# A change to a kernel

A Trainium2 kernel in Tile for eight cores. Each change is traced through the code before it is run; then its result is given, and at the end why.

## The inputs

From the reference program:

~~~python
D_MODEL = 1024
BATCH = 1
SEQ = 2048
DEPTH = 1
MIX_WIDTH = D_MODEL
HG_HEADS = 4
HG_DK = 128
HG_DV = 128
HG_KEY_WIDTH = HG_HEADS * HG_DK
HG_VAL_WIDTH = HG_HEADS * HG_DV
HG_CHUNK = 64
ATT_HEADS = 8
ATT_KV_HEADS = 2
ATT_GROUP = ATT_HEADS // ATT_KV_HEADS
ATT_HD = 64
ATT_Q_WIDTH = ATT_HEADS * ATT_HD
ATT_KV_WIDTH = ATT_KV_HEADS * ATT_HD
WINDOW = 128
ATT_BLOCK = 128
HG_COLS = 2 * HG_KEY_WIDTH + 2 * HG_VAL_WIDTH
ATT_COLS = ATT_Q_WIDTH + 2 * ATT_KV_WIDTH
IN_COLS = HG_COLS + ATT_COLS
D_FF = 2816
CONV_W = 3
EPS = 1e-6
kernel_name = "hymba_hgrn2_swa_sink_convffn"
_drawn_inputs = setup_float32
def setup_float32(seed: int = 0) -> dict:
    key = jax.random.key(0)
    ks = jax.random.split(key, 16)
    f32 = jnp.float32
    nrm = lambda k, shape, s: jax.random.normal(k, shape, f32) * s
    return {
        "x": jax.random.normal(ks[0], (BATCH, SEQ, D_MODEL), f32),
        "norm_mix_w": 1.0 + nrm(ks[1], (DEPTH, D_MODEL), 0.02),
        "w_in": nrm(ks[2], (DEPTH, D_MODEL, IN_COLS), D_MODEL ** -0.5),
        "b_attn": nrm(ks[3], (DEPTH, ATT_COLS), 0.02),
        "lb_logits": nrm(ks[4], (DEPTH + 1, HG_KEY_WIDTH), 0.1),
        "hg_norm_w": 1.0 + nrm(ks[5], (DEPTH, HG_DV), 0.02),
        "sinks": nrm(ks[6], (DEPTH, ATT_HEADS), 0.5),
        "w_out": nrm(ks[7], (DEPTH, MIX_WIDTH, D_MODEL), MIX_WIDTH ** -0.5),
        "norm_ffn_w": 1.0 + nrm(ks[8], (DEPTH, D_MODEL), 0.02),
        "w_gate": nrm(ks[9], (DEPTH, D_MODEL, D_FF), D_MODEL ** -0.5),
        "w_up": nrm(ks[10], (DEPTH, D_MODEL, D_FF), D_MODEL ** -0.5),
        "conv_w": nrm(ks[11], (DEPTH, CONV_W, D_FF), CONV_W ** -0.5),
        "conv_b": nrm(ks[12], (DEPTH, D_FF), 0.02),
        "w_down": nrm(ks[13], (DEPTH, D_FF, D_MODEL), D_FF ** -0.5),
        "final_norm_w": 1.0 + nrm(ks[14], (D_MODEL,), 0.02),
    }
def setup_float32(seed=0):
    import zlib
    import numpy as np
    out = dict(_drawn_inputs(seed))
    spreads = {}
    factors = {'norm_mix_w': 2.805,
     'b_attn': 12.252,
     'hg_norm_w': 5.616,
     'sinks': 64.0,
     'norm_ffn_w': 4.266,
     'conv_b': 5.941,
     'final_norm_w': 23.56}
    for name, (base, spread) in spreads.items():
        noise = np.random.default_rng([zlib.crc32(name.encode()), seed]).standard_normal(out[name].shape)
        drawn = base * np.exp(spread * noise) if base else spread * noise
        out[name] = __import__('jax').numpy.asarray(drawn.astype(out[name].dtype))
    for name, factor in factors.items():
        out[name] = (out[name] * factor).astype(out[name].dtype)
    return out
def setup_inputs():
    return {k: jnp.asarray(v).astype(jnp.bfloat16) for k, v in setup_float32(0).items()}
~~~

## The kernel

This version passes the check below.

~~~python
import numpy as np
import concourse.bass as bass
import concourse.tile as tile
from concourse import mybir
from concourse.masks import make_identity
F32 = mybir.dt.float32
BF = mybir.dt.bfloat16
U16 = mybir.dt.uint16
AF = mybir.ActivationFunctionType
OP = mybir.AluOpType
AX = mybir.AxisListType
P = 128
D = 1024
KO = 8
FF = 2816
NFT = 22
EPS = 1e-6
NEG = -1e30
GROUPS = [list(range(8))]
def input_shard_spec():
    return {}
def kernel(tc, ins, outs):
    nc = tc.nc
    from contextlib import ExitStack
    with ExitStack() as es:
        es.enter_context(tc.manual_schedule())
        build(tc, nc, ins, outs, es)
def build(tc, nc, ins, outs, es):
    from contextlib import ExitStack
    out = outs[0]
    x2 = ins["x"][0]
    pid = nc.partition_id()
    V, S, G, T = nc.vector, nc.scalar, nc.gpsimd, nc.tensor
    const = es.enter_context(tc.sbuf_pool(name="const", bufs=1))
    wpool = es.enter_context(tc.sbuf_pool(name="wpool", bufs=1))
    keep = es.enter_context(tc.sbuf_pool(name="keep", bufs=1))
    small = es.enter_context(tc.sbuf_pool(name="small", bufs=1))
    mm = es.enter_context(tc.psum_pool(name="mm", bufs=4))
    tr = es.enter_context(tc.psum_pool(name="tr", bufs=2))
    acc = es.enter_context(tc.psum_pool(name="acc", bufs=1))
    mixes = ExitStack()
    act = mixes.enter_context(tc.sbuf_pool(name="act", bufs=1))
    rot = mixes.enter_context(tc.sbuf_pool(name="rot", bufs=2))
    def mmt(name):
        return mm.tile([P, 512], F32, name=name, tag="mm")
    def trt(name):
        return tr.tile([P, 1024], BF, name=name, tag="tr")
    w_in = ins["w_in"][0].rearrange("(ko p) n -> p ko n", p=P)
    w_out = ins["w_out"][0].rearrange("(k p) n -> p k n", p=P)
    w_gate = ins["w_gate"][0].rearrange("(ko p) n -> p ko n", p=P)
    w_up = ins["w_up"][0].rearrange("(ko p) n -> p ko n", p=P)
    w_down = ins["w_down"][0].rearrange("(kt p) n -> p kt n", p=P)
    paced = []
    def wdma(dst, src, eng=None, depth=2):
        d = (eng or nc.sync).dma_start(dst, src)
        if len(paced) >= depth:
            tc.add_manual_dep(d.ins, paced[-depth].name,
                              mybir.DependencyInfo(mybir.DependencyClass.Sync, mybir.DependencyReason.DATA),
                              reason="pace")
        paced.append(d.ins)
    def wtile(name, tag, k=KO, n=512):
        return wpool.tile([P, k, n], BF, name=name, tag=tag)
    S.preload_act_table_set("natural_log_exp_and_others")
    R_NM, R_BA, R_LB = 0, 8, 14
    parA = const.tile([32, P], BF, name="parA")
    ba = ins["b_attn"][0]
    S.dma_start(parA[R_NM:R_NM + 8, :], ins["norm_mix_w"][0].rearrange("(r p) -> r p", p=P))
    S.dma_start(parA[R_LB:R_LB + 8, :], ins["lb_logits"][:, :].rearrange("l (r p) -> (l r) p", p=P))
    S.dma_start(parA[R_BA:R_BA + 4, :].rearrange("j (c d) -> j c d", c=2), ba[0:512].rearrange("(c j d) -> j c d", c=2, j=4))
    S.dma_start(parA[R_BA + 4:R_BA + 6, :], ba[512:768].rearrange("(r p) -> r p", p=P))
    xt0 = keep.tile([P, D], BF, name="xt0")
    xt1 = keep.tile([P, D], BF, name="xt1")
    xth = rot.tile([P, D], BF, name="xth", tag="pts")
    nc.sync.dma_start(xt0[:], x2[bass.ds(pid * 256, P), :])
    nc.sync.dma_start(xt1[:], x2[bass.ds(pid * 256 + 128, P), :])
    xtiles = [xth, xt0, xt1]
    w_f = wtile("w_f", "s0")
    nc.sync.dma_start(w_f[:, 0:4, :], w_in[:, 0:4, 512:1024])
    nc.sync.dma_start(w_f[:, 4:8, :], w_in[:, 4:8, 512:1024])
    prev = nc.snap((pid + 7) % 8)
    nc.sync.dma_start(xth[:], x2[bass.ds(prev * 256 + 128, P), :])
    ident = const.tile([P, P], BF, name="ident")
    make_identity(nc, ident[:])
    zrow = const.tile([P, 512], BF, name="zrow")
    V.memset(zrow[:], 0.0)
    ones1 = const.tile([1, P], BF, name="ones1")
    V.memset(ones1[:], 1.0)
    epsb = const.tile([P, 1], F32, name="epsb")
    V.memset(epsb[:], EPS)
    tab = np.zeros((8, 16), np.float32)
    for c in range(8):
        tab[c, :8] = (np.arange(8) < c).astype(np.float32)
        tab[c, 8] = 1.0 if c > 0 else 0.0
        tab[c, 9] = 0.0 if c > 0 else NEG
    tabd = nc.inline_tensor(tab, name="coretab")
    ct = const.tile([P, 16], F32, name="ct")
    G.dma_start(ct[:], tabd[bass.ds(pid, 1), :].broadcast_to([P, 16]))
    bv = const.tile([1, P], BF, name="bv")
    G.dma_start(bv[:], ba[640:768].unsqueeze(0))
    sink = const.tile([P, 8], BF, name="sink")
    G.dma_start(sink[:], ins["sinks"][:, :].broadcast_to([P, 8]))
    R_NF, R_CW, R_CB, R_HN = 0, 8, 74, 96
    parB = const.tile([P, P], BF, name="parB")
    G.dma_start(parB[R_NF:R_NF + 8, :], ins["norm_ffn_w"][0].rearrange("(r p) -> r p", p=P))
    G.dma_start(parB[R_CW:R_CW + 66, :], ins["conv_w"][0].rearrange("c (r p) -> (c r) p", p=P))
    G.dma_start(parB[R_CB:R_CB + 22, :], ins["conv_b"][0].rearrange("(r p) -> r p", p=P))
    G.dma_start(parB[R_HN:R_HN + 1, :], ins["hg_norm_w"][:, :])
    seg = const.tile([P, 2, 256], BF, name="seg")
    V.memset(seg[:], 1.0)
    V.memset(seg[:, :, 0:1], 0.0)
    cmask = const.tile([P, 512], BF, name="cmask")
    V.memset(cmask[:], 1.0)
    mb = const.tile([P, 256], BF, name="mb")
    V.memset(mb[:], 0.0)
    G.affine_select(out=mb[:, 0:P], in_=mb[:, 0:P], pattern=[[1, P]], compare_op=OP.is_ge,
                    fill=NEG, base=-1, channel_multiplier=-1)
    G.affine_select(out=mb[:, P:256], in_=mb[:, P:256], pattern=[[-1, P]], compare_op=OP.is_ge,
                    fill=NEG, base=0, channel_multiplier=1)
    G.affine_select(out=cmask[:], in_=cmask[:], pattern=[[0, 4], [1, P]], compare_op=OP.is_ge,
                    fill=0.0, base=0, channel_multiplier=-1)
    scs = []
    for t in range(2):
        sc = act.tile([P, 512], BF, name=f"sc{t}")
        G.memset(sc[:], 0.0)
        scs.append(sc)
    allst = act.tile([P, 8, 520], U16, name="allst")
    va = act.tile([P, 3, 2, 65], BF, name="va")
    V.memset(va[:, :, :, 64:65], 1.0)
    colls = ExitStack()
    cc1 = colls.enter_context(tc.collective(replica_groups=GROUPS, shared_outs=[allst[:]], sems=1))
    w_kv = wtile("w_kv", "h", KO, 256)
    wdma(w_kv[:], w_in[:, :, 2560:2816])
    w_aq = wpool.tile([P, KO, 4, 2, 64], BF, name="w_aq", tag="s3")
    for j in range(4):
        for c in range(2):
            c0 = 2048 + (c * 4 + j) * 64
            wdma(w_aq[:, :, j, c, :], w_in[:, :, c0:c0 + 64], depth=8)
    w_i = wtile("w_i", "s1")
    wdma(w_i[:], w_in[:, :, 1024:1536])
    w_q = wtile("w_q", "s2")
    wdma(w_q[:], w_in[:, :, 0:512])
    w_g = wtile("w_g", "s4")
    wdma(w_g[:], w_in[:, :, 1536:2048])
    wo = [wtile("wo0", "s5", 4, D), wtile("wo1", "s6", 4, D)]
    wdma(wo[1][:], w_out[:, 4:8, :])
    wdma(wo[0][:], w_out[:, 0:4, :])
    wu, wg_ = [], []
    def fchunk(lst, src, name, c, tag):
        n = min(512, FF - c * 512)
        t_ = wtile(f"{name}{c}", tag, KO, n)
        lst.append(t_)
        wdma(t_[:], src[:, :, c * 512:c * 512 + n])
    fchunk(wu, w_up, "u", 0, "s7")
    fchunk(wg_, w_gate, "g", 0, "s8")
    fchunk(wu, w_up, "u", 1, "s9")
    wm = mmt("warm")
    for _ in range(14):
        T.matmul(wm[:], lhsT=zrow[:, 0:P], rhs=zrow[:], start=True, stop=True)
    def rsqrt(dst, ssum, n, tag):
        ln = small.tile([P, dst.shape[1]], F32, name=f"ln_{tag}")
        S.activation(ln[:], ssum, AF.Ln, scale=1.0 / n, bias=epsb[:])
        S.activation(dst, ln[:], AF.Exp, scale=-0.5)
    uT = act.tile([P, KO, 384], BF, name="uT")
    pA_ps = trt("pA_ps")
    T.transpose(pA_ps[:, 0:22], parA[0:22, :], ident[0:22, 0:22])
    pA = const.tile([P, 32], F32, name="pA")
    ssx = {}
    for i in (1, 2, 0):
        ssx[i] = small.tile([P, 1], F32, name=f"ssx{i}")
    invx = {}
    def xstat(i):
        junk = rot.tile([P, D], BF, name="junk", tag="e" if i == 2 else "junkTrue", bufs=None if i == 2 else 1)
        if i == 2:
            V.tensor_tensor_reduce(junk[:], xtiles[i][:], xtiles[i][:], 1.0, 0.0, OP.mult, OP.add, ssx[i][:])
        else:
            S.activation(junk[:], xtiles[i][:], AF.Square, accum_out=ssx[i][:])
        invx[i] = small.tile([P, 1], F32, name=f"invx{i}")
        rsqrt(invx[i][:], ssx[i][:], D, f"x{i}")
    tps = {}
    def xtrans(i):
        xn = rot.tile([P, D], BF, name="xn", tag="xn")
        V.tensor_scalar(xn[:], xtiles[i][:], invx[i][:], None, OP.mult)
        tp = trt("xtp")
        for k in range(KO):
            T.transpose(tp[:, k * P:(k + 1) * P], xn[:, k * P:(k + 1) * P], ident[:])
        tps[i] = tp
    def xevac(i):
        V.tensor_tensor(uT[:, :, i * P:(i + 1) * P], tps[i][:].rearrange("p (k t) -> p k t", k=KO),
                        pA[:, R_NM:R_NM + 8].unsqueeze(2).broadcast_to([P, KO, P]), OP.mult)
    V.tensor_copy(pA[:, 0:22], pA_ps[:, 0:22])
    xstat(1)
    xtrans(1)
    xstat(2)
    xevac(1)
    xtrans(2)
    xevac(2)
    xstat(0)
    S.preload_act_table_set("exp_and_others")
    lbd = small.tile([P, 4], F32, name="lbd")
    V.tensor_tensor(lbd[:], pA[:, R_LB:R_LB + 4], pA[:, R_LB + 4:R_LB + 8], OP.subtract)
    bk8 = small.tile([P, 1], F32, name="bk8")
    V.tensor_scalar(bk8[:], pA[:, R_BA + 4:R_BA + 5], 0.125, None, OP.mult)
    lbt = small.tile([P, 4], F32, name="lbt")
    S.activation(lbt[:], lbd[:], AF.Tanh, scale=0.5)
    cs = small.tile([P, 4], F32, name="cs")
    ncs = small.tile([P, 4], F32, name="ncs")
    omc = small.tile([P, 4], F32, name="omc")
    V.tensor_scalar(cs[:], lbt[:], -0.25, 0.25, OP.mult, OP.add)
    V.tensor_scalar(cs[:], cs[:], 0.5 - 1.4e-5, None, OP.min)
    V.tensor_scalar(ncs[:], cs[:], -1.0, None, OP.mult)
    V.tensor_scalar(omc[:], cs[:], -1.0, 1.0, OP.mult, OP.add)
    uo = slice(128, 384)
    def projT(dst, wt, c0):
        for k in range(KO):
            T.matmul(dst, lhsT=wt[:, k, c0:c0 + P], rhs=uT[:, k, uo], start=(k == 0), stop=(k == KO - 1))
    def projN(ps, wt, c0, n, tok, stop=True):
        for k in range(KO):
            T.matmul(ps, lhsT=uT[:, k, tok], rhs=wt[:, k, c0:c0 + n], start=(k == 0), stop=(stop and k == KO - 1))
    def flat(t_):
        return t_.rearrange("p h t -> p (h t)")
    th = act.tile([P, 4, 256], F32, name="th")
    lf = act.tile([P, 4, 256], F32, name="lf")
    kk = act.tile([P, 4, 256], BF, name="kk")
    bc = act.tile([P, 4, 256], F32, name="bc")
    bcf = flat(bc[:])
    vh = act.tile([P, 2, 512], BF, name="vh")
    qh = act.tile([P, 4, 256], BF, name="qh")
    kT = act.tile([P, 384], BF, name="kT")
    qT = act.tile([P, 4, 256], BF, name="qT")
    gs = act.tile([P, 2, 512], BF, name="gs")
    mixT = act.tile([P, KO, 256], BF, name="mixT")
    kend = act.tile([P, 4, 256], BF, name="kend")
    pay = act.tile([P, 520], U16, name="pay")
    Q16 = act.tile([P, 4, 256], BF, name="Q16")
    K16 = act.tile([P, 4, 256], BF, name="K16")
    K32 = act.tile([P, 4, 256], BF, name="K32")
    qe = act.tile([P, 4, 256], BF, name="qe")
    def f_proj(g):
        ps = mmt("f_ps")
        for hh in range(2):
            projT(ps[:, hh * 256:hh * 256 + 256], w_f, (g * 2 + hh) * P)
        S.activation(th[:, g * 2:g * 2 + 2, :], ps[:].rearrange("p (h t) -> p h t", h=2), AF.Tanh, scale=0.5)
    def decay(h):
        G.tensor_scalar(kk[:, h, :], th[:, h, :], ncs[:, h:h + 1], cs[:, h:h + 1], OP.mult, OP.add)
        S.activation(lf[:, h, :], th[:, h, :], AF.Ln, scale=cs[:, h:h + 1], bias=omc[:, h:h + 1])
    def scan(g):
        V.tensor_tensor_scan(flat(bc[:, g * 2:g * 2 + 2, :]), flat(seg[:]), flat(lf[:, g * 2:g * 2 + 2, :]), 0.0,
                             OP.mult, OP.add)
    def v_proj(t):
        ps = mmt("v_ps")
        projN(ps[:], w_i, 0, 512, slice((t + 1) * P, (t + 2) * P))
        S.copy(vh[:, t, :], ps[:])
    def q_proj(g):
        ps = mmt("q_ps")
        for hh in range(2):
            projT(ps[:, hh * 256:hh * 256 + 256], w_q, (g * 2 + hh) * P)
        V.tensor_scalar(qh[:, g * 2:g * 2 + 2, :], ps[:].rearrange("p (h t) -> p h t", h=2), 128.0 ** -0.5, None, OP.mult)
    def g_proj(t):
        ps = mmt("g_ps")
        projN(ps[:], w_g, 0, 512, slice((t + 1) * P, (t + 2) * P))
        gt = rot.tile([P, 512], BF, name="gt", tag="gt")
        S.activation(gt[:], ps[:], AF.Tanh, scale=0.5)
        V.scalar_tensor_tensor(gs[:, t, :], gt[:], 1.0, ps[:], OP.add, OP.mult)
    def k_proj():
        ps = mmt("k_ps")
        for k in range(KO):
            T.matmul(ps[:, 0:384], lhsT=w_kv[:, k, 0:P], rhs=uT[:, k, :], start=(k == 0), stop=(k == KO - 1))
        V.tensor_scalar(kT[:], ps[:, 0:384], 0.125, bk8[:], OP.mult, OP.add)
    def va_proj():
        ps = mmt("va_ps")
        for i in range(3):
            projN(ps[:, i * P:(i + 1) * P], w_kv, P, P, slice(i * P, (i + 1) * P), stop=False)
            T.matmul(ps[:, i * P:(i + 1) * P], lhsT=ones1[:], rhs=bv[:], start=False, stop=True)
        V.tensor_copy(va[:, :, :, 0:64], ps[:, 0:384].rearrange("p (i c d) -> p i c d", i=3, c=2))
    def aq_proj(g):
        ps = mmt("aq_ps")
        for hh in range(2):
            for k in range(KO):
                T.matmul(ps[:, hh * 256:hh * 256 + 256], lhsT=w_aq[:, k, g * 2 + hh].rearrange("p c d -> p (c d)"),
                         rhs=uT[:, k, uo], start=(k == 0), stop=(k == KO - 1))
        for hh in range(2):
            j = g * 2 + hh
            if hh == 0:
                S.activation(qT[:, j, :], ps[:, hh * 256:hh * 256 + 256], AF.Identity, bias=pA[:, R_BA + j:R_BA + j + 1])
            else:
                V.tensor_scalar(qT[:, j, :], ps[:, hh * 256:hh * 256 + 256], pA[:, R_BA + j:R_BA + j + 1], None, OP.add)
    def kend_exp(g):
        ek = rot.tile([P, 2, 256], BF, name="ek", tag="gt")
        for hh in range(2):
            h = g * 2 + hh
            S.activation(ek[:, hh, :], bc[:, h, :], AF.Exp, scale=-1.0, bias=bc[:, h, 255:256])
        V.tensor_tensor(kend[:, g * 2:g * 2 + 2, :], ek[:], kk[:, g * 2:g * 2 + 2, :], OP.mult)
    kendT = act.tile([P, 1024], BF, name="kendT")
    def kend_T():
        ktp = trt("ktp")
        for h in range(4):
            for t in range(2):
                T.transpose(ktp[:, (h * 2 + t) * P:(h * 2 + t + 1) * P], kend[:, h, t * P:(t + 1) * P], ident[:])
        S.copy(kendT[:, 0:512], ktp[:, 0:512])
        V.tensor_copy(kendT[:, 512:1024], ktp[:, 512:1024])
    def state():
        st_ps = mmt("st_ps")
        for h in range(4):
            for t in range(2):
                T.matmul(st_ps[:, h * P:(h + 1) * P], lhsT=kendT[:, (h * 2 + t) * P:(h * 2 + t + 1) * P],
                         rhs=vh[:, t, h * P:(h + 1) * P], start=(t == 0), stop=(t == 1))
        S.copy(pay[:, 0:512].bitcast(BF), st_ps[:])
    def blk(ap, B):
        return ap.rearrange("p (n b) -> p n b", b=B)
    def ldiff(B):
        bv_ = blk(bcf, B)
        d = rot.tile([P, 1024], F32, name="d", tag="d")
        G.tensor_tensor(blk(d[:], B), bv_, bv_[:, :, B // 2 - 1:B // 2].broadcast_to([P, 1024 // B, B]), OP.subtract)
        return d
    def lexp(d, B):
        e = rot.tile([P, 1024], BF, name="e", tag="e")
        ev, dv, hB = blk(e[:], B), blk(d[:], B), B // 2
        S.activation(ev[:, :, 0:hB], dv[:, :, 0:hB], AF.Exp, scale=-1.0)
        S.activation(ev[:, :, hB:B], dv[:, :, hB:B], AF.Exp)
        return e
    def lmul(e, B, name):
        m = act.tile([P, 4, 256], BF, name=name)
        mv, ev, hB = blk(flat(m[:]), B), blk(e[:], B), B // 2
        V.tensor_tensor(mv[:, :, 0:hB], ev[:, :, 0:hB], blk(flat(kk[:]), B)[:, :, 0:hB], OP.mult)
        V.tensor_tensor(mv[:, :, hB:B], ev[:, :, hB:B], blk(flat(qh[:]), B)[:, :, hB:B], OP.mult)
        return m
    K32v = blk(flat(K32[:]), 32)
    def d16_():
        b16 = blk(bcf, 16)
        d16 = rot.tile([P, 1024], F32, name="d16", tag="d")
        G.tensor_tensor(blk(d16[:], 16), b16, b16[:, :, 7:8].broadcast_to([P, 64, 16]), OP.subtract)
        return d16
    def d32_():
        b32 = blk(bcf, 32)
        dB = rot.tile([P, 32, 16], F32, name="dB", tag="d")
        G.tensor_tensor(dB[:], b32[:, :, 0:16], b32[:, :, 23:24].broadcast_to([P, 32, 16]), OP.subtract)
        return dB
    def leaf_q(d16):
        e = rot.tile([P, 1024], BF, name="eq", tag="e")
        S.activation(e[:], d16[:], AF.Exp)
        V.tensor_tensor(flat(Q16[:]), e[:], flat(qh[:]), OP.mult)
    def leaf_k(d16):
        e = rot.tile([P, 1024], BF, name="ek16", tag="e")
        S.activation(e[:], d16[:], AF.Exp, scale=-1.0)
        V.tensor_tensor(flat(K16[:]), e[:], flat(kk[:]), OP.mult)
    def leaf_32(dB):
        e = rot.tile([P, 32, 16], BF, name="eB", tag="e")
        S.activation(e[:], dB[:], AF.Exp, scale=-1.0)
        V.tensor_tensor(K32v[:, :, 0:16], e[:], blk(flat(kk[:]), 32)[:, :, 0:16], OP.mult)
        V.tensor_copy(K32v[:, :, 16:32], blk(flat(K16[:]), 32)[:, :, 16:32])
    def from_start():
        e = rot.tile([P, 1024], BF, name="eqe", tag="e")
        S.activation(e[:], bcf, AF.Exp)
        V.tensor_tensor(flat(qe[:]), e[:], flat(qh[:]), OP.mult)
    sinkv = sink[:].rearrange("p (c j) -> p c j", c=2)
    ons = [act.tile([P, 8, 64], BF, name=f"on{t}") for t in range(2)]
    att = {}
    mb0 = const.tile([P, 256], BF, name="mb0")
    def a_scores(t, g):
        mbt = mb0 if t == 0 else mb
        mx = small.tile([P, 2, 2], F32, name=f"mx{t}{g}")
        pss = []
        for c in range(2):
            r = slice(c * 64, c * 64 + 64)
            ps = mmt("s_ps")
            T.matmul(ps[:], lhsT=ident[:], rhs=mbt[:].unsqueeze(1).broadcast_to([P, 2, 256]), start=True,
                     stop=False, skip_group_check=True)
            for jj in range(2):
                T.matmul(ps[:, jj * 256:jj * 256 + 256], lhsT=qT[r, g * 2 + jj, t * P:(t + 1) * P],
                         rhs=kT[r, t * P:t * P + 256], start=False, stop=True, skip_group_check=True)
            V.tensor_reduce(mx[:, c, :], ps[:].rearrange("p (h k) -> p h k", h=2), AX.X, OP.max)
            pss.append(ps)
        sk = sinkv[:, :, g * 2:g * 2 + 2]
        nm = small.tile([P, 2, 2], F32, name=f"nm{t}{g}")
        V.tensor_tensor(nm[:], mx[:], sk, OP.max)
        V.tensor_scalar(nm[:], nm[:], -1.0, None, OP.mult)
        es_ = small.tile([P, 2, 2], F32, name=f"es{t}{g}")
        V.tensor_tensor(es_[:], nm[:], sk, OP.add)
        pe_ = rot.tile([P, 2, 2, 256], BF, name="pe", tag="pe")
        for c in range(2):
            for jj in range(2):
                S.activation(pe_[:, c, jj, :], pss[c][:, jj * 256:jj * 256 + 256], AF.Exp, bias=nm[:, c, jj:jj + 1])
        S.activation(es_[:], es_[:], AF.Exp)
        att[t, g] = (pe_, es_)
    def a_out(t, g):
        pe_, es_ = att[t, g]
        ptp = trt("ptp")
        for c in range(2):
            for jj in range(2):
                for kb in range(2):
                    i = (c * 2 + jj) * 2 + kb
                    T.transpose(ptp[:, i * P:(i + 1) * P], pe_[:, c, jj, kb * P:(kb + 1) * P], ident[:])
        pts = rot.tile([P, 1024], BF, name="pts", tag="pts")
        S.copy(pts[:, 0:512], ptp[:, 0:512])
        V.tensor_copy(pts[:, 512:1024], ptp[:, 512:1024])
        att[t, g] = (pts, es_)
    def a_pv(t, g):
        pts, es_ = att[t, g]
        po = acc.tile([P, 2, 2, 65], F32, name="po", tag=f"o_ps{g}")
        for c in range(2):
            for jj in range(2):
                for kb in range(2):
                    i = (c * 2 + jj) * 2 + kb
                    T.matmul(po[:, c, jj, :], lhsT=pts[:, i * P:(i + 1) * P], rhs=va[:, t + kb, c, :], start=(kb == 0),
                             stop=(kb == 1), skip_group_check=True)
        sm = small.tile([P, 2, 2, 1], F32, name=f"sm{t}{g}")
        V.tensor_tensor(sm[:], po[:, :, :, 64:65], es_[:].unsqueeze(3), OP.add)
        V.reciprocal(sm[:], sm[:])
        V.tensor_tensor(ons[t][:].rearrange("p (c j) d -> p c j d", c=2)[:, :, g * 2:g * 2 + 2, :], po[:, :, :, 0:64],
                        sm[:].broadcast_to([P, 2, 2, 64]), OP.mult)
    def a_fin(t):
        tp = trt("otp")
        onf = ons[t][:].rearrange("p h d -> p (h d)")
        for k in range(4):
            T.transpose(tp[:, k * P:(k + 1) * P], onf[:, k * P:(k + 1) * P], ident[:])
        S.copy(mixT[:, 4:8, t * P:(t + 1) * P], tp[:, 0:512].rearrange("p (j t) -> p j t", j=4))
    def h_scores(t):
        ps = mmt("sc_ps")
        T.matmul(ps[:], lhsT=zrow[:, 0:P], rhs=zrow[:], start=True, stop=False, skip_group_check=True)
        for h in range(4):
            o = h * P
            tb = t * P
            T.matmul(ps[0:64, o + 64:o + P], lhsT=m128[:, h, tb:tb + 64], rhs=m128[:, h, tb + 64:tb + P],
                     start=False, stop=False, skip_group_check=True)
            for j in range(2):
                s0 = 64 * j
                T.matmul(ps[s0:s0 + 32, o + s0 + 32:o + s0 + 64], lhsT=m64[:, h, tb + s0:tb + s0 + 32],
                         rhs=m64[:, h, tb + s0 + 32:tb + s0 + 64], start=False, stop=False, skip_group_check=True)
            for j in range(4):
                s0 = 32 * j
                T.matmul(ps[s0:s0 + 16, o + s0:o + s0 + 16], lhsT=K16[:, h, tb + s0:tb + s0 + 16],
                         rhs=Q16[:, h, tb + s0:tb + s0 + 16], start=False, stop=False, skip_group_check=True,
                         tile_position=(0, s0))
                T.matmul(ps[s0:s0 + 32, o + s0 + 16:o + s0 + 32], lhsT=K32[:, h, tb + s0:tb + s0 + 32],
                         rhs=Q16[:, h, tb + s0 + 16:tb + s0 + 32], start=False, stop=(h == 3 and j == 3),
                         skip_group_check=True)
        V.copy_predicated(scs[t][:], cmask[:].bitcast(U16), ps[:])
    scx = act.tile([P, 512], BF, name="scx")
    def x_scores():
        x_ps = mmt("x_ps")
        for h in range(4):
            T.matmul(x_ps[:, h * P:(h + 1) * P], lhsT=m256[:, h, 0:P], rhs=m256[:, h, P:256], start=True, stop=True)
        S.copy(scx[:], x_ps[:])
    W = small.tile([P, 7, 4], F32, name="W")
    dgs = {}
    def weights():
        Lall = small.tile([P, 8, 4], F32, name="Lall")
        V.tensor_tensor(Lall[:], allst[:, :, 512:520].bitcast(F32), ct[:, 0:8].unsqueeze(2).broadcast_to([P, 8, 4]), OP.mult)
        suf = small.tile([P, 7, 4], F32, name="suf")
        V.tensor_copy(suf[:, 6, :], Lall[:, 7, :])
        for j in range(5, -1, -1):
            V.tensor_tensor(suf[:, j, :], suf[:, j + 1, :], Lall[:, j + 1, :], OP.add)
        S.activation(W[:], suf[:], AF.Exp)
        V.tensor_tensor(W[:], W[:], ct[:, 0:7].unsqueeze(2).broadcast_to([P, 7, 4]), OP.mult)
    def diags(h, eng, js, tag):
        t_ = rot.tile([P, len(js), P], BF, name="dg" + tag, tag="dg" + tag)
        for i, j in enumerate(js):
            eng.tensor_scalar(t_[:, i, :], ident[:], W[:, j, h:h + 1], None, OP.mult)
            dgs[h, j] = t_[:, i, :]
    Sin = act.tile([P, 512], BF, name="Sin")
    o_ps = []
    def state_in(si_ps, h):
        for j in range(7):
            T.matmul(si_ps[:, h * P:(h + 1) * P], lhsT=dgs[h, j], rhs=allst[:, j, h * P:(h + 1) * P].bitcast(BF),
                     start=(j == 0), stop=(j == 6))
    def intra(t):
        ps = acc.tile([P, 512], F32, name=f"o_ps{t}", tag=f"o_ps{t}")
        for h in range(4):
            T.matmul(ps[:, h * P:(h + 1) * P], lhsT=scs[t][:, h * P:(h + 1) * P], rhs=vh[:, t, h * P:(h + 1) * P],
                     start=(h == 0), stop=False, skip_group_check=True)
        if t == 1:
            for h in range(4):
                T.matmul(ps[:, h * P:(h + 1) * P], lhsT=scx[:, h * P:(h + 1) * P], rhs=vh[:, 0, h * P:(h + 1) * P],
                         start=False, stop=False, skip_group_check=True)
        o_ps.append(ps)
    def inter(t):
        for h in range(4):
            T.matmul(o_ps[t][:, h * P:(h + 1) * P], lhsT=qe[:, h, t * P:(t + 1) * P], rhs=Sin[:, h * P:(h + 1) * P],
                     start=False, stop=(h == 3), skip_group_check=True)
    def o_norm(t):
        sso = small.tile([P, 4], F32, name=f"sso{t}")
        for h in range(4):
            junk = rot.tile([P, D], BF, name="junk", tag="junkTrue", bufs=1)
            S.activation(junk[:, 0:P], o_ps[t][:, h * P:(h + 1) * P], AF.Square, accum_out=sso[:, h:h + 1])
        invo = small.tile([P, 4], F32, name=f"invo{t}")
        rsqrt(invo[:], sso[:], 128, f"o{t}")
        og = rot.tile([P, 512], BF, name="og", tag="gt")
        for h in range(4):
            V.scalar_tensor_tensor(og[:, h * P:(h + 1) * P], o_ps[t][:, h * P:(h + 1) * P], invo[:, h:h + 1],
                                   gs[:, t, h * P:(h + 1) * P], OP.mult, OP.mult)
        return og
    def o_T(t, og):
        otp = trt("otp")
        for h in range(4):
            T.transpose(otp[:, h * P:(h + 1) * P], og[:, h * P:(h + 1) * P], ident[:])
        V.tensor_scalar(mixT[:, 0:4, t * P:(t + 1) * P], otp[:, 0:512].rearrange("p (h t) -> p h t", h=4),
                        hnw[:], None, OP.mult)
    h_ps = {}
    def outproj(t, n, ks, first, last):
        if first:
            h_ps[t, n] = mmt("h_ps")
        for k in ks:
            T.matmul(h_ps[t, n][:], lhsT=mixT[:, k, t * P:(t + 1) * P], rhs=wo[k // 4][:, k % 4, n * 512:n * 512 + 512],
                     start=(first and k == ks[0]), stop=(last and k == ks[-1]))
    f_proj(0)
    f_proj(1)
    S.preload_act_table_set("natural_log_exp_and_others")
    xtrans(0)
    xevac(0)
    for h in range(4):
        decay(h)
    k_proj()
    va_proj()
    scan(0)
    scan(1)
    aq_proj(0)
    kend_exp(0)
    kend_exp(1)
    V.tensor_copy(pay[:, 512:520].bitcast(F32), bc[:, :, 255])
    d128 = ldiff(128)
    d64 = ldiff(64)
    V.tensor_copy(mb0[:, P:256], mb[:, P:256])
    V.tensor_scalar(mb0[:, 0:P], mb[:, 0:P], ct[:, 9:10], None, OP.add)
    aq_proj(1)
    v_proj(0)
    a_scores(0, 0)
    v_proj(1)
    e128 = lexp(d128, 128)
    kend_T()
    q_proj(0)
    state()
    q_proj(1)
    inc = cc1.remote_dma_broadcast_einops(allst[:], pay[:], remote_sem=cc1.sems[0], repeat="R p f -> S p R f")
    cc1.wait_inc(cc1.sems[0], inc, acquire=[allst[:]])
    colls.close()
    a_out(0, 0)
    e64 = lexp(d64, 64)
    d16 = d16_()
    m128 = lmul(e128, 128, "m128")
    a_scores(0, 1)
    m64 = lmul(e64, 64, "m64")
    leaf_q(d16)
    leaf_k(d16)
    dB = d32_()
    a_pv(0, 0)
    g_proj(0)
    leaf_32(dB)
    d256 = ldiff(256)
    a_out(0, 1)
    g_proj(1)
    S.preload_act_table_set("natural_log_exp_and_others")
    a_scores(1, 0)
    a_pv(0, 1)
    h_scores(0)
    a_fin(0)
    weights()
    for h in range(4):
        diags(h, G, (4, 5, 6), "b")
    from_start()
    e256 = lexp(d256, 256)
    a_out(1, 0)
    m256 = lmul(e256, 256, "m256")
    h_scores(1)
    for h in (0, 1):
        diags(h, V, (0, 1, 2, 3), "a")
    a_scores(1, 1)
    si_ps = tr.tile([P, 512], F32, name="si_ps", tag="tr")
    state_in(si_ps, 0)
    state_in(si_ps, 1)
    a_pv(1, 0)
    for h in (2, 3):
        diags(h, V, (0, 1, 2, 3), "a")
    x_scores()
    state_in(si_ps, 2)
    state_in(si_ps, 3)
    S.copy(Sin[:], si_ps[:])
    a_out(1, 1)
    intra(0)
    inter(0)
    og0 = o_norm(0)
    a_pv(1, 1)
    pB_ps = trt("pB_ps")
    T.transpose(pB_ps[:, 0:97], parB[0:97, :], ident[0:97, 0:97])
    pB = const.tile([P, P], F32, name="pB")
    V.tensor_copy(pB[:, 0:97], pB_ps[:, 0:97])
    hnw = const.tile([P, 1], F32, name="hnw")
    V.tensor_scalar(hnw[:], pB[:, R_HN:R_HN + 1], 0.5, None, OP.mult)
    a_fin(1)
    intra(1)
    inter(1)
    og1 = o_norm(1)
    AT, HG = (4, 5, 6, 7), (0, 1, 2, 3)
    outproj(0, 0, AT, True, False)
    outproj(0, 1, AT, True, False)
    o_T(0, og0)
    outproj(1, 0, AT, True, False)
    outproj(1, 1, AT, True, False)
    o_T(1, og1)
    hres = keep.tile([P, 2, D], F32, name="hres")
    vT = keep.tile([P, KO, 258], BF, name="vT")
    for t in range(2):
        ss2 = small.tile([P, 2], F32, name=f"ss2{t}")
        for n in range(2):
            ps = h_ps[t, n]
            outproj(t, n, HG, False, True)
            V.tensor_tensor(hres[:, t, n * 512:n * 512 + 512], ps[:], xtiles[t + 1][:, n * 512:n * 512 + 512], OP.add)
            junk = rot.tile([P, D], BF, name="junk", tag="junkTrue", bufs=1)
            S.activation(junk[:, 0:512], hres[:, t, n * 512:n * 512 + 512], AF.Square, accum_out=ss2[:, n:n + 1])
        ssum = small.tile([P, 1], F32, name=f"ssh{t}")
        V.tensor_tensor(ssum[:], ss2[:, 0:1], ss2[:, 1:2], OP.add)
        invh = small.tile([P, 1], F32, name=f"invh{t}")
        rsqrt(invh[:], ssum[:], D, f"h{t}")
        vn = rot.tile([P, D], BF, name="vn", tag="xn")
        V.tensor_scalar(vn[:, 0:512], hres[:, t, 0:512], invh[:], None, OP.mult)
        S.activation(vn[:, 512:1024], hres[:, t, 512:1024], AF.Copy, scale=invh[:])
        tp = trt("vtp")
        for k in range(KO):
            T.transpose(tp[:, k * P:(k + 1) * P], vn[:, k * P:(k + 1) * P], ident[:])
        for a in range(2):
            V.tensor_tensor(vT[:, a * 4:a * 4 + 4, 2 + t * P:2 + (t + 1) * P],
                            tp[:, a * 512:a * 512 + 512].rearrange("p (k t) -> p k t", k=4),
                            pB[:, R_NF + a * 4:R_NF + a * 4 + 4].unsqueeze(2).broadcast_to([P, 4, P]), OP.mult)
    S.preload_act_table_set("silu_and_others")
    hsend = keep.tile([P, 16], BF, name="hsend")
    V.tensor_copy(hsend[:].rearrange("p (k c) -> p k c", c=2), vT[:, :, 256:258])
    hall = keep.tile([P, 8, 16], BF, name="hall")
    with tc.collective(replica_groups=GROUPS, shared_outs=[hall[:]], sems=1) as cc:
        inc = cc.remote_dma_broadcast_einops(hall[:], hsend[:], remote_sem=cc.sems[0], repeat="R p f -> S p R f")
        cc.wait_inc(cc.sems[0], inc, acquire=[hall[:]])
    fchunk(wg_, w_gate, "g", 1, "s0")
    fchunk(wu, w_up, "u", 2, "s1")
    fchunk(wg_, w_gate, "g", 2, "s2")
    fchunk(wu, w_up, "u", 3, "s3")
    fchunk(wg_, w_gate, "g", 3, "s4")
    fchunk(wu, w_up, "u", 5, "h")
    fchunk(wu, w_up, "u", 4, "s6")
    wu[4], wu[5] = wu[5], wu[4]
    fchunk(wg_, w_gate, "g", 4, "s5")
    mixes.close()
    act = es.enter_context(tc.sbuf_pool(name="late", bufs=1, reuse_waits="tile"))
    rot = es.enter_context(tc.sbuf_pool(name="lrot", bufs=2, reuse_waits="tile"))
    upT = act.tile([P, NFT, 256], BF, name="upT")
    aT = act.tile([P, NFT, 256], BF, name="aT")
    fnw = act.tile([P, D], BF, name="fnw")
    wd = []
    AHEAD = 8
    def up(ft):
        wt = wu[ft // 4]
        c0 = (ft % 4) * P
        ps = mmt("up_ps")
        for k in range(KO):
            T.matmul(ps[:, 0:256], lhsT=wt[:, k, c0:c0 + P], rhs=vT[:, k, 2:258], start=(k == 0), stop=(k == KO - 1))
        S.copy(upT[:, ft, :], ps[:, 0:256])
    def gate(ft):
        wt = wg_[ft // 4]
        c0 = (ft % 4) * P
        ps = mmt("gate_ps")
        for k in range(KO):
            T.matmul(ps[:, 0:258], lhsT=wt[:, k, c0:c0 + P], rhs=vT[:, k, :], start=(k == 0), stop=(k == KO - 1))
        y = rot.tile([P, 256], F32, name="y", tag="y")
        S.activation(y[:], ps[:, 0:256], AF.Identity, scale=pB[:, R_CW + ft:R_CW + ft + 1],
                     bias=pB[:, R_CB + ft:R_CB + ft + 1])
        y2 = rot.tile([P, 256], F32, name="y2", tag="y2")
        V.scalar_tensor_tensor(y2[:], ps[:, 1:257], pB[:, R_CW + 22 + ft:R_CW + 23 + ft], y[:], OP.mult, OP.add)
        y3 = rot.tile([P, 256], F32, name="y3", tag="y3")
        V.scalar_tensor_tensor(y3[:], ps[:, 2:258], pB[:, R_CW + 44 + ft:R_CW + 45 + ft], y2[:], OP.mult, OP.add)
        return y3
    def gate_fin(ft, y3):
        sg = rot.tile([P, 256], BF, name="sg", tag="sg")
        S.activation(sg[:], y3[:], AF.Silu)
        G.tensor_tensor(aT[:, ft, :], sg[:], upT[:, ft, :], OP.mult)
    def dchunk(c, tag):
        n = 4 if c < 5 else 2
        t_ = wtile(f"d{c}", tag, n, D)
        wdma(t_[:], w_down[:, c * 4:c * 4 + n, :])
        wd.append(t_)
    for ft in range(AHEAD):
        up(ft)
        if ft == 3:
            fchunk(wg_, w_gate, "g", 5, "s7")
    V.tensor_scalar(vT[:, :, 0:2].unsqueeze(1), hall[:, bass.ds(prev, 1), :].rearrange("p r (k c) -> p r k c", c=2),
                    ct[:, 8:9], None, OP.mult)
    nc.sync.dma_start(fnw[:], ins["final_norm_w"][:].unsqueeze(0).broadcast_to([P, D]))
    frees = {0: [(0, "s9")], 4: [(1, "s8")], 8: [(2, "s0"), (3, "s1")], 12: [(4, "s2")], 16: [(5, "s3")]}
    pend = []
    for ft in range(NFT):
        for c, tag in frees.get(ft, ()):
            dchunk(c, tag)
        pend.append((ft, gate(ft)))
        if ft + AHEAD < NFT:
            up(ft + AHEAD)
        if len(pend) > 1:
            gate_fin(*pend.pop(0))
    gate_fin(*pend.pop(0))
    S.preload_act_table_set("natural_log_exp_and_others")
    outv = out[0].rearrange("(r t p) n -> t p r n", t=2, p=P)
    for t in range(2):
        ss2 = small.tile([P, 2], F32, name=f"ssf2{t}")
        pss = [mmt("d_ps0"), mmt("d_ps1")]
        for n in range(2):
            for k in range(NFT):
                T.matmul(pss[n][:], lhsT=aT[:, k, t * P:(t + 1) * P], rhs=wd[k // 4][:, k % 4, n * 512:n * 512 + 512],
                         start=(k == 0), stop=(k == NFT - 1))
            V.tensor_tensor(hres[:, t, n * 512:n * 512 + 512], pss[n][:], hres[:, t, n * 512:n * 512 + 512], OP.add)
            junk = rot.tile([P, 512], BF, name="junk", tag="junk", bufs=1)
            S.activation(junk[:], hres[:, t, n * 512:n * 512 + 512], AF.Square, accum_out=ss2[:, n:n + 1])
        ssum = small.tile([P, 1], F32, name=f"ssf{t}")
        V.tensor_tensor(ssum[:], ss2[:, 0:1], ss2[:, 1:2], OP.add)
        invf = small.tile([P, 1], F32, name=f"invf{t}")
        rsqrt(invf[:], ssum[:], D, f"f{t}")
        fin = act.tile([P, D], BF, name=f"fin{t}")
        V.scalar_tensor_tensor(fin[:], hres[:, t, :], invf[:], fnw[:], OP.mult, OP.mult)
        rv = act.tile([P, 8, D], BF, name=f"rv{t}")
        with tc.collective(replica_groups=GROUPS, shared_outs=[rv[:]], sems=1) as cc:
            inc = cc.remote_dma_broadcast_einops(rv[:], fin[:], remote_sem=cc.sems[0], repeat="R p f -> S p R f")
            cc.wait_inc(cc.sems[0], inc, acquire=[rv[:]])
        nc.sync.dma_start(outv[t], rv[:])
~~~

## The check

Each version is built for the chip and then run in the instruction-level simulator with its race detector on. The run must end, and the outputs must be finite and agree with the reference within bounds. A version can fail by a data race, a semaphore race, a deadlock, NaN or inf, wrong values, a read of memory that it has not written, or a refusal by the build. The simulator fills memory that was never written with NaN and refuses most reads of bytes that still belong to an earlier tile. Tile gives a tile its slot at its first write; tiles of one tag take their slots in the order in which the code first writes them, while other ready work may be reordered; a deadlock over slots is found when the kernel is built.

## Change 1, to the kernel above

~~~diff
--- before.py
+++ after.py
@@ -154,8 +154,10 @@
     fchunk(wg_, w_gate, "g", 0, "s8")
     fchunk(wu, w_up, "u", 1, "s9")
     wm = mmt("warm")
-    for _ in range(14):
-        T.matmul(wm[:], lhsT=zrow[:, 0:P], rhs=zrow[:], start=True, stop=True)
+    def warm(n):
+        for _ in range(n):
+            T.matmul(wm[:], lhsT=zrow[:, 0:P], rhs=zrow[:], start=True, stop=True)
+    warm(8)
     def rsqrt(dst, ssum, n, tag):
         ln = small.tile([P, dst.shape[1]], F32, name=f"ln_{tag}")
         S.activation(ln[:], ssum, AF.Ln, scale=1.0 / n, bias=epsb[:])
@@ -164,6 +166,7 @@
     pA_ps = trt("pA_ps")
     T.transpose(pA_ps[:, 0:22], parA[0:22, :], ident[0:22, 0:22])
     pA = const.tile([P, 32], F32, name="pA")
+    warm(4)
     ssx = {}
     for i in (1, 2, 0):
         ssx[i] = small.tile([P, 1], F32, name=f"ssx{i}")
@@ -187,12 +190,12 @@
     def xevac(i):
         V.tensor_tensor(uT[:, :, i * P:(i + 1) * P], tps[i][:].rearrange("p (k t) -> p k t", k=KO),
                         pA[:, R_NM:R_NM + 8].unsqueeze(2).broadcast_to([P, KO, P]), OP.mult)
+    xstat(1)
+    xstat(2)
     V.tensor_copy(pA[:, 0:22], pA_ps[:, 0:22])
-    xstat(1)
     xtrans(1)
-    xstat(2)
+    xtrans(2)
     xevac(1)
-    xtrans(2)
     xevac(2)
     xstat(0)
     S.preload_act_table_set("exp_and_others")
@@ -205,10 +208,12 @@
     cs = small.tile([P, 4], F32, name="cs")
     ncs = small.tile([P, 4], F32, name="ncs")
     omc = small.tile([P, 4], F32, name="omc")
+    nsink = small.tile([P, 8], BF, name="nsink")
     V.tensor_scalar(cs[:], lbt[:], -0.25, 0.25, OP.mult, OP.add)
     V.tensor_scalar(cs[:], cs[:], 0.5 - 1.4e-5, None, OP.min)
     V.tensor_scalar(ncs[:], cs[:], -1.0, None, OP.mult)
     V.tensor_scalar(omc[:], cs[:], -1.0, 1.0, OP.mult, OP.add)
+    V.tensor_scalar(nsink[:], sink[:], -1.0, None, OP.mult)
     uo = slice(128, 384)
     def projT(dst, wt, c0):
         for k in range(KO):
@@ -318,7 +323,7 @@
         S.activation(ev[:, :, 0:hB], dv[:, :, 0:hB], AF.Exp, scale=-1.0)
         S.activation(ev[:, :, hB:B], dv[:, :, hB:B], AF.Exp)
         return e
-    def lmul(e, B, name):
+    def lmul(e, B, name, V=V):
         m = act.tile([P, 4, 256], BF, name=name)
         mv, ev, hB = blk(flat(m[:]), B), blk(e[:], B), B // 2
         V.tensor_tensor(mv[:, :, 0:hB], ev[:, :, 0:hB], blk(flat(kk[:]), B)[:, :, 0:hB], OP.mult)
@@ -351,8 +356,9 @@
     def from_start():
         e = rot.tile([P, 1024], BF, name="eqe", tag="e")
         S.activation(e[:], bcf, AF.Exp)
-        V.tensor_tensor(flat(qe[:]), e[:], flat(qh[:]), OP.mult)
+        G.tensor_tensor(flat(qe[:]), e[:], flat(qh[:]), OP.mult)
     sinkv = sink[:].rearrange("p (c j) -> p c j", c=2)
+    nsinkv = nsink[:].rearrange("p (c j) -> p c j", c=2)
     ons = [act.tile([P, 8, 64], BF, name=f"on{t}") for t in range(2)]
     att = {}
     mb0 = const.tile([P, 256], BF, name="mb0")
@@ -372,8 +378,7 @@
             pss.append(ps)
         sk = sinkv[:, :, g * 2:g * 2 + 2]
         nm = small.tile([P, 2, 2], F32, name=f"nm{t}{g}")
-        V.tensor_tensor(nm[:], mx[:], sk, OP.max)
-        V.tensor_scalar(nm[:], nm[:], -1.0, None, OP.mult)
+        V.scalar_tensor_tensor(nm[:], mx[:], -1.0, nsinkv[:, :, g * 2:g * 2 + 2], OP.mult, OP.min)
         es_ = small.tile([P, 2, 2], F32, name=f"es{t}{g}")
         V.tensor_tensor(es_[:], nm[:], sk, OP.add)
         pe_ = rot.tile([P, 2, 2, 256], BF, name="pe", tag="pe")
@@ -503,10 +508,10 @@
             T.matmul(h_ps[t, n][:], lhsT=mixT[:, k, t * P:(t + 1) * P], rhs=wo[k // 4][:, k % 4, n * 512:n * 512 + 512],
                      start=(first and k == ks[0]), stop=(last and k == ks[-1]))
     f_proj(0)
+    xtrans(0)
     f_proj(1)
+    xevac(0)
     S.preload_act_table_set("natural_log_exp_and_others")
-    xtrans(0)
-    xevac(0)
     for h in range(4):
         decay(h)
     k_proj()
@@ -523,82 +528,82 @@
     V.tensor_scalar(mb0[:, 0:P], mb[:, 0:P], ct[:, 9:10], None, OP.add)
     aq_proj(1)
     v_proj(0)
+    kend_T()
     a_scores(0, 0)
     v_proj(1)
-    e128 = lexp(d128, 128)
-    kend_T()
-    q_proj(0)
     state()
-    q_proj(1)
     inc = cc1.remote_dma_broadcast_einops(allst[:], pay[:], remote_sem=cc1.sems[0], repeat="R p f -> S p R f")
     cc1.wait_inc(cc1.sems[0], inc, acquire=[allst[:]])
     colls.close()
+    e128 = lexp(d128, 128)
+    d16 = d16_()
+    a_scores(0, 1)
+    q_proj(0)
+    e64 = lexp(d64, 64)
+    dB = d32_()
     a_out(0, 0)
-    e64 = lexp(d64, 64)
-    d16 = d16_()
+    a_scores(1, 0)
+    q_proj(1)
+    a_pv(0, 0)
+    a_out(0, 1)
     m128 = lmul(e128, 128, "m128")
-    a_scores(0, 1)
     m64 = lmul(e64, 64, "m64")
+    leaf_k(d16)
     leaf_q(d16)
-    leaf_k(d16)
-    dB = d32_()
-    a_pv(0, 0)
+    d256 = ldiff(256)
     g_proj(0)
+    a_pv(0, 1)
+    a_scores(1, 1)
     leaf_32(dB)
-    d256 = ldiff(256)
-    a_out(0, 1)
+    a_out(1, 0)
     g_proj(1)
     S.preload_act_table_set("natural_log_exp_and_others")
-    a_scores(1, 0)
-    a_pv(0, 1)
+    a_pv(1, 0)
     h_scores(0)
-    a_fin(0)
     weights()
     for h in range(4):
         diags(h, G, (4, 5, 6), "b")
+    a_out(1, 1)
+    a_fin(0)
+    h_scores(1)
+    e256 = lexp(d256, 256)
+    m256 = lmul(e256, 256, "m256", G)
     from_start()
-    e256 = lexp(d256, 256)
-    a_out(1, 0)
-    m256 = lmul(e256, 256, "m256")
-    h_scores(1)
+    a_pv(1, 1)
     for h in (0, 1):
         diags(h, V, (0, 1, 2, 3), "a")
-    a_scores(1, 1)
     si_ps = tr.tile([P, 512], F32, name="si_ps", tag="tr")
     state_in(si_ps, 0)
     state_in(si_ps, 1)
-    a_pv(1, 0)
+    x_scores()
     for h in (2, 3):
         diags(h, V, (0, 1, 2, 3), "a")
-    x_scores()
+    a_fin(1)
+    intra(0)
+    intra(1)
     state_in(si_ps, 2)
     state_in(si_ps, 3)
     S.copy(Sin[:], si_ps[:])
-    a_out(1, 1)
-    intra(0)
     inter(0)
-    og0 = o_norm(0)
-    a_pv(1, 1)
+    inter(1)
     pB_ps = trt("pB_ps")
     T.transpose(pB_ps[:, 0:97], parB[0:97, :], ident[0:97, 0:97])
+    AT, HG = (4, 5, 6, 7), (0, 1, 2, 3)
+    outproj(0, 0, AT, True, False)
+    outproj(0, 1, AT, True, False)
+    outproj(1, 0, AT, True, False)
+    outproj(1, 1, AT, True, False)
+    og0 = o_norm(0)
     pB = const.tile([P, P], F32, name="pB")
     V.tensor_copy(pB[:, 0:97], pB_ps[:, 0:97])
     hnw = const.tile([P, 1], F32, name="hnw")
     V.tensor_scalar(hnw[:], pB[:, R_HN:R_HN + 1], 0.5, None, OP.mult)
-    a_fin(1)
-    intra(1)
-    inter(1)
+    o_T(0, og0)
     og1 = o_norm(1)
-    AT, HG = (4, 5, 6, 7), (0, 1, 2, 3)
-    outproj(0, 0, AT, True, False)
-    outproj(0, 1, AT, True, False)
-    o_T(0, og0)
-    outproj(1, 0, AT, True, False)
-    outproj(1, 1, AT, True, False)
     o_T(1, og1)
     hres = keep.tile([P, 2, D], F32, name="hres")
     vT = keep.tile([P, KO, 258], BF, name="vT")
-    for t in range(2):
+    def residual(t):
         ss2 = small.tile([P, 2], F32, name=f"ss2{t}")
         for n in range(2):
             ps = h_ps[t, n]
@@ -606,6 +611,8 @@
             V.tensor_tensor(hres[:, t, n * 512:n * 512 + 512], ps[:], xtiles[t + 1][:, n * 512:n * 512 + 512], OP.add)
             junk = rot.tile([P, D], BF, name="junk", tag="junkTrue", bufs=1)
             S.activation(junk[:, 0:512], hres[:, t, n * 512:n * 512 + 512], AF.Square, accum_out=ss2[:, n:n + 1])
+        return ss2
+    def h_norm(t, ss2):
         ssum = small.tile([P, 1], F32, name=f"ssh{t}")
         V.tensor_tensor(ssum[:], ss2[:, 0:1], ss2[:, 1:2], OP.add)
         invh = small.tile([P, 1], F32, name=f"invh{t}")
@@ -613,6 +620,8 @@
         vn = rot.tile([P, D], BF, name="vn", tag="xn")
         V.tensor_scalar(vn[:, 0:512], hres[:, t, 0:512], invh[:], None, OP.mult)
         S.activation(vn[:, 512:1024], hres[:, t, 512:1024], AF.Copy, scale=invh[:])
+        return vn
+    def h_T(t, vn):
         tp = trt("vtp")
         for k in range(KO):
             T.transpose(tp[:, k * P:(k + 1) * P], vn[:, k * P:(k + 1) * P], ident[:])
@@ -620,7 +629,25 @@
             V.tensor_tensor(vT[:, a * 4:a * 4 + 4, 2 + t * P:2 + (t + 1) * P],
                             tp[:, a * 512:a * 512 + 512].rearrange("p (k t) -> p k t", k=4),
                             pB[:, R_NF + a * 4:R_NF + a * 4 + 4].unsqueeze(2).broadcast_to([P, 4, P]), OP.mult)
+    vn0 = h_norm(0, residual(0))
+    ssq1 = residual(1)
+    h_T(0, vn0)
+    vn1 = h_norm(1, ssq1)
     S.preload_act_table_set("silu_and_others")
+    AHEAD = 8
+    up_ps = {}
+    def up_half(ft, t):
+        wt = wu[ft // 4]
+        c0 = (ft % 4) * P
+        if t == 0 and ft % 2 == 0:
+            up_ps[ft // 2] = mmt("up_ps")
+        o = (ft % 2) * 256 + t * P
+        for k in range(KO):
+            T.matmul(up_ps[ft // 2][:, o:o + P], lhsT=wt[:, k, c0:c0 + P], rhs=vT[:, k, 2 + t * P:2 + (t + 1) * P],
+                     start=(k == 0), stop=(k == KO - 1), skip_group_check=True)
+    for ft in range(AHEAD):
+        up_half(ft, 0)
+    h_T(1, vn1)
     hsend = keep.tile([P, 16], BF, name="hsend")
     V.tensor_copy(hsend[:].rearrange("p (k c) -> p k c", c=2), vT[:, :, 256:258])
     hall = keep.tile([P, 8, 16], BF, name="hall")
@@ -643,7 +670,6 @@
     aT = act.tile([P, NFT, 256], BF, name="aT")
     fnw = act.tile([P, D], BF, name="fnw")
     wd = []
-    AHEAD = 8
     def up(ft):
         wt = wu[ft // 4]
         c0 = (ft % 4) * P
@@ -675,7 +701,9 @@
         wdma(t_[:], w_down[:, c * 4:c * 4 + n, :])
         wd.append(t_)
     for ft in range(AHEAD):
-        up(ft)
+        up_half(ft, 1)
+        if ft % 2:
+            S.copy(upT[:, ft - 1:ft + 1, :], up_ps[ft // 2][:].rearrange("p (f t) -> p f t", f=2))
         if ft == 3:
             fchunk(wg_, w_gate, "g", 5, "s7")
     V.tensor_scalar(vT[:, :, 0:2].unsqueeze(1), hall[:, bass.ds(prev, 1), :].rearrange("p r (k c) -> p r k c", c=2),
~~~

### Trace

**Step 1. Inventory.**
- `warm(n)`: 8+4 matmuls into `wm` (tag `mm`) instead of 14.
- x prologue: `xstat(2)` and `xtrans(2)` earlier. Tags `tr`, `xn`, `e`, `junkTrue`.
- `nsink` [128,8] bf16 added; `nm` becomes one `scalar_tensor_tensor`.
- `lmul` gains an engine argument; m256 and the `qe` product go to `G`.
- `xtrans(0)` between the two `f_proj`; `xevac(0)` before the preload.
- Middle reordered: attention, hgrn levels, cc1, states. Tags `e`, `d`, `pe`, `pts`, `gt`, `dga`, `dgb`, `mm`, `tr`, `o_ps0/1`.
- Residual loop split into `residual`, `h_norm`, `h_T`.
- `up_half` fills four `mm` banks before the halo collective and completes them after it.

**Step 2. Prologue.** `tr` has 2 slots: pA_ps, xtp1, then xtp2 in pA_ps's slot. Its reader `V.tensor_copy(pA...)` now stands before both `xtrans`, so xtp2 can proceed. xtp0 takes xtp1's slot, freed by `xevac(1)`. xn0 takes xn1's slot after its transposes. `xevac(1)` reads `pA` after the copy. `wm` is last written by `warm(4)`, before `f_ps`, so its bank frees in time for `va_ps`. `k_proj`, the first reader of uT columns 0:128, follows `xevac(0)`.

**Step 3. `nsink`.** Its source `sink` is filled by a DMA issued much earlier, a dependency Tile tracks. Negating bf16 is exact. `nm = min(-mx, -sink) = -max(mx, sink)`, equal to the two removed lines. The shapes are [128,2,2] on all three operands, all in SBUF from partition 0. `es_` still adds `sk`. Value unchanged.

**Step 4. Tags `d` and `e` (2 slots each).** `d`: d128 A, d64 B, d16 A (after `lexp(d128)`), dB B (after `lexp(d64)`), d256 A (after both leaves read d16). Every freeing reader precedes the new write in the code. `e`: junk, e128, e64 in junk's slot, then leaf_k's in e128's slot after `m128`, leaf_q's in e64's slot after `m64`, leaf_32's, then e256 after leaf_q's product, then eqe after leaf_32's product. Could `S` block at leaf_k for `m128` while `V` waits on `S`? `m128` needs `qh` from both `q_proj`, evacuated by `V` earlier, and e128 is already issued on `S`. No cycle. `leaf_32` copies K16 after `leaf_k`, as its last line requires.

**Step 5. Tags `pe`, `pts`, `acc`.** pe: (0,0), (0,1), (1,0), (1,1). `a_out(0,0)` precedes `a_scores(1,0)`, and `a_out(0,1)` precedes `a_scores(1,1)`. pts: xth, (0,0), (0,1) in xth's slot, (1,0) after `a_pv(0,0)`, (1,1) after `a_pv(0,1)`. o_ps0: po(0,0), po(1,0), intra(0); o_ps1: po(0,1), po(1,1), intra(1). Each earlier owner's `V` reads are issued first. `ons` is whole before each `a_fin`.

**Step 6. Tag `mm`, 4 banks.** From aq1 on: v0, two s00, v1, st, two s01, q0, two s10, q1, g0, two s11, g1, sc0, sc1, x, four h. Each tile has a bank once those up to the one four earlier are freed: for q1 the last of these is the second s01, read by exps already issued on `S`; for the first s11 the first s10, likewise; for h00 g1, read in `g_proj(1)`. All consumers stand earlier on their engines. No cycle.

**Step 7. `dgb` and the new `G` work.** `diags(h, G, (4,5,6), "b")` runs for h=0..3 with 2 slots, so `G` stops at h=2 until `state_in(si_ps, 0)` has read h=0. Now m256 and `qe` queue behind that stop. Does anything ahead of `state_in(0)` need them? On `T` before it: a_out(1,1), a_fin(0), h_scores(1), a_pv(1,1); none reads m256 or `qe`. On `V`: the copies of a_out(1,1) and h_scores(1), a_pv(1,1) and diags 0,1, equally free of them. `S` issues e256 and eqe without needing m256 or `qe`. `state_in(0)` and `(1)` therefore run, `G` finishes h=2,3, then m256. `x_scores`, the first m256 reader, comes after both. Had it stood before them, `T` and `G` would have blocked each other; the printed order avoids that. diags 2,3 on `V` wait for the same two calls. `qe` is read only by `inter`.

**Step 8. `tr` around si_ps.** ptp(1,1), otp0, si_ps in ptp's slot, otp1 in otp0's, pB_ps after `S.copy(Sin...)`. That copy needs state_in(2),(3), both issued before. The later otp for `o_T(0)` follows otp1's copy; `o_T(1)` follows the pB copy. `hnw` is assigned before the first `o_T`.

**Step 9. GpSimd operands.** m256 and `qe` read bf16 SBUF and write bf16 SBUF. The Trainium skill's PSUM page bars GpSimd from PSUM; none is involved.

**Step 10. o_ps groups.** intra(0) and intra(1) open in separate banks; `scx` is copied before intra(1), scs[1] written in h_scores(1). Only h=0 has start, so `inter` accumulates onto set bits.

**Step 11. Collective 1.** `pay` is complete after `state()`; the wait precedes `weights()`, allst's first reader. Its position against `state()` and `colls.close()` is kept.

**Step 12. Residual split.** The four AT groups occupy all banks; `residual(t)` closes them with HG, after both `o_T`. vn0 and vn1 use two xn slots. `ssq1` reaches `h_norm(1)`. The Silu preload follows the Ln/Exp of `h_norm(1)`.

**Step 13. `up_half`.** up_ps[0..3] take the banks freed by the four `hres` adds, all issued earlier. Held across the collective, they meet no other `mm` request until `gate(0)`, after the four copies. A start clears the whole bank's bits on the 32-partition quadrants its output touches, by the skill's PSUM page. Is a partial sum lost? Group (ft,0) finishes its 8 matmuls before (ft+1,0) starts in that bank, and t=1 groups start later; only closed groups lose bits, and data stays. Offsets are 0, 256, then 128, 384: all 512 columns are written. The copy's (f,t) view gives f=ft%2 and 256 tokens, matching `upT[:, ft-1:ft+1, :]`. t=0 reads vT 2:130, written by `h_T(0)`; t=1 reads 130:258, written by `h_T(1)`. wu holds u0 and u1, enough for ft 0..7. g5 overwrites "s7" after up_half(3,1), u0's last reader.

**Step 14. Weighing.** No fault is found. The riskiest new access is m256 on `G` behind the `dgb` wait, closed by `state_in(si_ps, 1)` preceding `x_scores()`. The next is the shared up_ps banks, closed by each group's uninterrupted k loop. The forecast is a pass.

Verdict before the run: it passes the check (chance of passing: 87 in 100).

### Result

The version passed the check.

## Why change 1 passed

A near version deadlocked:

~~~text
concourse.bass_interp.DeadlockException: Deadlock detected!
Tile ek16_686 (needed by I-687, InstActivation from kernel.py::349) is waiting for a slot of tag 'e' of pool 'rot' (bufs=2); all of that tag's slots are held by e_561, e_605.
Tile d_698 (needed by I-699, InstTensorTensor from kernel.py::318) is waiting for a slot of tag 'd' (without tag= or offset=, a tile's tag is its name) of pool 'rot' (bufs=2); all of that tag's slots are held by d16_564, dB_608.
Tile u4_1268 (needed by I-1269, InstDMACopy from kernel.py::55) is waiting for a slot of tag 's6' of pool 'wpool' (bufs=1); all of that tag's slots are held by wo1_235.
[cut]
~~~

From that version to this one:

~~~diff
--- before.py
+++ after.py
@@ -547,7 +547,7 @@
     a_pv(0, 0)
     a_out(0, 1)
-    leaf_k(d16)
     m128 = lmul(e128, 128, "m128")
     m64 = lmul(e64, 64, "m64")
+    leaf_k(d16)
     leaf_q(d16)
     d256 = ldiff(256)
~~~

The passing order holds because `m128` and `m64` are traced before `leaf_k(d16)`. Tag `e` of `rot` has `bufs=2`. The tiles reach it in the order junk, e128, e64, leaf_k's, leaf_q's, leaf_32's, e256, eqe. The tile of leaf_k takes e128's slot, which frees only when both `V.tensor_tensor` calls of `m128 = lmul(e128, 128, "m128")` have read it. Here those calls stand ahead of leaf_k's own product on `V`, and need only `kk`, `qh` and e128, all issued earlier.

The near version had `leaf_k(d16)` first. Its Exp on `S` waited for a slot while `V`, under `tc.manual_schedule()`, stood at leaf_k's product into `K16`, which needs that Exp. The `m128` product that would free the slot was behind it. The message fits: `ek16_686` waits for tag `e`, held by `e_561` and `e_605`, likely e128 and e64. `d_698`, likely d256, waits because d16's readers are the stalled leaves; `u4_1268` waits for `wo1_235`, whose readers in `outproj` come later. Both are likely consequences.

The rule, from the message and the code: with every slot of a tag held, the release must not stand behind work that needs the new tile.

The trace in hindsight. The forecast was right. Step 4 decided it: it places leaf_k's tile "in e128's slot after `m128`", asks whether `S` could block there while `V` waits on `S`, and closes it with `qh` being evacuated earlier. That is the very cycle of the near version. Step 14 named another place as the riskiest, m256 on `G` behind the `dgb` wait; `x_scores()` does follow `state_in(si_ps, 1)`, so that reason holds too, and no run of a version with the reverse order is shown. The slot counts for `e`, `d`, `mm` and `tr` recount as stated. The pass settles in the simulator the doubts over the shared `up_ps` banks and the new `G` products; it settles nothing about a chip.

To carry over. When stages that share a two-slot tag are reordered under a manual schedule, check for each new tile that the readers freeing its slot are issued before any instruction on their engine that needs that new tile.
